# A change to a kernel

A Trainium2 kernel in Tile. Each change is traced through the code before it is run; then its result is given, and at the end why.

## The inputs

From the reference program:

~~~python
D_MODEL = 1024
BATCH = 1
SEQ = 256
DEPTH = 2
GRID_W = 64
NA_HEADS = 8
NA_HEAD_DIM = 64
NA_WIN_R = 8
NA_WIN_C = 16
NA_W = NA_HEADS * NA_HEAD_DIM
MLA_HEADS = 4
MLA_Q_RANK = 384
MLA_KV_RANK = 256
MLA_NOPE = 128
MLA_ROPE = 64
MLA_V = 128
MLA_QK = MLA_NOPE + MLA_ROPE
MLA_W = MLA_HEADS * MLA_V
GQA_HEADS = 8
GQA_KV_HEADS = 2
GQA_HEAD_DIM = 64
GQA_WINDOW = 128
GQA_Q_W = GQA_HEADS * GQA_HEAD_DIM
GQA_KV_W = GQA_KV_HEADS * GQA_HEAD_DIM
BLOCK = 128
N_BRANCH = 3
D_FF = 2816
CONV_W = 3
ROPE_THETA = 10000.0
EPS = 1e-6
NEG_INF = -1e30
IN_SPLITS = (3 * NA_W, MLA_Q_RANK, MLA_KV_RANK, MLA_ROPE, GQA_Q_W, 2 * GQA_KV_W, N_BRANCH * D_MODEL)
IN_W = 3 * NA_W + MLA_Q_RANK + MLA_KV_RANK + MLA_ROPE + GQA_Q_W + 2 * GQA_KV_W + N_BRANCH * D_MODEL
CTX_LEN = 256
HEAD_DIM = 64
ATTN_DIM = D_MODEL // 2
N_Q_HEADS = ATTN_DIM // HEAD_DIM
N_KV_HEADS = N_Q_HEADS // 4
Q_PER_KV = N_Q_HEADS // N_KV_HEADS
KV_DIM = N_KV_HEADS * HEAD_DIM
GMLP_DIM = D_MODEL - ATTN_DIM
def setup_inputs(seed=0):
    out = dict(first_inputs(seed))
    for name, value in second_inputs(seed + 1).items():
        if name != "x":
            out[name + "_2"] = value
    return out
def setup_inputs(seed=0):
    import zlib
    import numpy as np
    out = dict(_drawn_inputs(seed))
    spreads = {}
    factors = {'norm1_g': 2.704,
     'b_gate': 8.0,
     'na_rpb': 3.493,
     'mla_qa_g': 8.0,
     'mla_kva_g': 6.903,
     'gqa_sink': 8.0,
     'norm1_g_2': 4.273,
     'q_norm_g_2': 8.0,
     'k_norm_g_2': 8.0,
     'gmlp_norm_g_2': 6.998,
     'b_spatial_2': 7.148,
     'norm2_g_2': 2.85}
    for name, (base, spread) in spreads.items():
        noise = np.random.default_rng([zlib.crc32(name.encode()), seed]).standard_normal(out[name].shape)
        drawn = base * np.exp(spread * noise) if base else spread * noise
        out[name] = __import__('jax').numpy.asarray(drawn.astype(out[name].dtype))
    for name, factor in factors.items():
        out[name] = (out[name] * factor).astype(out[name].dtype)
    return out
~~~

## The kernel

This version passes the check below. Parts that the changes do not touch are left out, as marked.

~~~python
import math
from contextlib import ExitStack, nullcontext
from functools import partial
import numpy as np
import concourse.bass as bass
import concourse.tile as tile
from concourse import mybir
from concourse.masks import make_identity
F32 = mybir.dt.float32
F32R = mybir.dt.float32r
I32 = mybir.dt.int32
AF = mybir.ActivationFunctionType
ALU = mybir.AluOpType
AX = mybir.AxisListType
PSUM = bass.MemoryType.PSUM
P = 128
D = 1024
T = 256
TE = T + 2
KD = D // P
L = 2
EPS = 1e-6
NEG = -1e30
FF = 2816
KF = FF // P
EARLY = 2
NT = 6
NT2 = 4
NKF = 5
NP = 4
PACT = (False, False, False, False)
PIN = (True, True, True, True)
WV2 = (0.4, 1.0)
NMR = 2
MOFF = 200
PIPE = 1
WV = (0.35, 0.9, 0.4)
R1 = ((0.0, 1.0, 0.0, 1.0), (0.0, 1.0, 0.0, 1.0))
R2 = (1.0, 1.0, 2.0)
SWAP16 = [i ^ 16 for i in range(32)]
def program(tc, A, out, stop=None):
    nc = tc.nc
    V, S, G, PE = nc.vector, nc.scalar, nc.gpsimd, nc.tensor
    count = [0]
    def mk(pool, shape, dtype=F32, tag=None, bufs=None):
        count[0] += 1
        kw = {} if bufs is None else {"bufs": bufs}
        return pool.tile(shape, dtype, tag=tag, name=f"{tag}_{count[0]}", **kw)
    top = ExitStack()
    with top:
        cp = top.enter_context(tc.tile_pool(name="cp", bufs=1))
        up = top.enter_context(tc.tile_pool(name="up", bufs=8))
        wp = top.enter_context(tc.tile_pool(name="wp", bufs=5))
        sp = top.enter_context(tc.tile_pool(name="sp", bufs=4))
        pa = top.enter_context(tc.tile_pool(name="pa", bufs=4, space=PSUM))
        pss = top.enter_context(tc.tile_pool(name="pss", bufs=2, space=PSUM))
        pst = top.enter_context(tc.tile_pool(name="pst", bufs=1, space=PSUM))
        pso = top.enter_context(tc.tile_pool(name="pso", bufs=1, space=PSUM))
        def acc():
            return mk(pa, [P, 512], tag="acc")
        def small(shape, dtype=F32, tag="sm", bufs=4):
            return mk(sp, shape, dtype, tag=tag, bufs=bufs)
        def u8(shape, dtype=F32):
            return mk(up, shape, dtype, tag="u8")
        xx = mk(cp, [P, KD, 2 * T], tag="xx")
        def const(key, pool=cp):
            t = mk(pool, list(A[key].shape), tag="c_" + key, bufs=1)
            nc.sync.dma_start(t, A[key])
            return t
        par1 = const("par1")
        for k in range(0, KD, 2):
            nc.sync.dma_start(xx[:, k : k + 2, 0:T], A["xT"][:, k : k + 2, :])
        ident = mk(cp, [P, P], tag="ident")
        make_identity(nc, ident)
        ones = mk(cp, [P, P], tag="ones")
        V.memset(ones, 1.0)
        mhalf = mk(cp, [P, 16], tag="mhalf")
        V.memset(mhalf, -0.5)
        last_lo, pin = [None], [None]
        def load_w(ap, *cuts, by_piece=False):
            raw = mk(wp, [P, 2048], tag="raw", bufs=3)
            if not by_piece:
                nc.sync.dma_start(raw[:, : cuts[-1]], ap)
            pieces, a = [], 0
            for b in cuts:
                if by_piece:
                    nc.sync.dma_start(raw[:, a:b], ap[:, a:b])
                hi = mk(wp, [P, 1024], F32R, tag="hi")
                lo = mk(wp, [P, 1024], F32R, tag="lo")
                S.copy(hi[:, : b - a], raw[:, a:b])
                with tc.issue_after(pin[0].ins) if pin[0] is not None else nullcontext():
                    last_lo[0] = V.tensor_sub(lo[:, : b - a], raw[:, a:b], hi[:, : b - a].bitcast(F32))
                pieces.append((hi, lo))
                a = b
            tick()
            return pieces
        def mm3(ps, a, b, start, stop):
            PE.matmul(ps, a[0], b[0], start=start, stop=False)
            PE.matmul(ps, a[0], b[1], start=False, stop=False)
            return PE.matmul(ps, a[1], b[0], start=False, stop=stop)
        def at(pair, *ix):
            return pair[0][ix], pair[1][ix]
        def mm_w(ps, piece, c0, kts, x, start=True, stop=True):
            for k in range(kts):
                c = c0 + k * P
                ins = mm3(ps, at(piece, slice(None), slice(c, c + P)), x(k), start and k == 0, stop and k == kts - 1)
            return ins
        def mm_pair(pss2, pieces, x, order=range(KD), late=2):
            for part in (order[: KD - late], order[KD - late :]):
                for ps, piece in zip(pss2, pieces):
                    for k in part:
                        mm3(ps, at(piece, slice(None), slice(k * P, k * P + P)), x(k), k == order[0], k == order[-1])
        def split(src, hi, lo, scale=None):
            if scale is None:
                S.copy(hi, src)
                return V.tensor_sub(lo, src, hi.bitcast(F32))
            else:
                S.activation(hi, src, AF.Copy, scale=scale)
                return V.scalar_tensor_tensor(lo, src, scale, hi.bitcast(F32), op0=ALU.mult, op1=ALU.subtract)
        def rsqrt(src, shape, scale, eps):
            n = int(np.prod(shape[1:]))
            kw = {"bufs": 2} if n > 8 else {}
            big = "L" if n > 8 else ""
            v = small(shape, tag="rs_v" + big, **kw)
            V.tensor_scalar(v, src, scale, eps, op0=ALU.mult, op1=ALU.add)
            y = small(shape, tag="rs_y" + big, **kw)
            G.tensor_tensor(y, v, mhalf[:, :n] if len(shape)==2 else mhalf[:, :n].rearrange('p (a b) -> p a b', b=shape[2]), op=ALU.pow)
            return y
        def rows_of(col, row):
            ps = mk(pso, [P, 512], tag="o")
            for b in range(2):
                dg = mk(sp, [P, P], tag="diag", bufs=2)
                last = V.tensor_scalar_mul(dg, ident, col[:, b : b + 1])
                PE.matmul(ps[:, b * P : (b + 1) * P], ones, dg, start=True, stop=True)
            S.copy(row, ps[:, 0:T])
            return last
        def square_sum(pool, bufs, srcs, scales=None):
            total = mk(pool, [P, T], tag="nt", bufs=bufs)
            for k, src in enumerate(srcs):
                dst = total if k == 0 else mk(pool, [P, T], tag="nt", bufs=bufs)
                S.activation(dst, src, AF.Square, scale=1.0 if scales is None else scales[:, k : k + 1])
                if k:
                    V.tensor_add(total, total, dst)
            return total
        def col_sums(*totals):
            ps = mk(pso, [P, 512], tag="o")
            for i, total in enumerate(totals):
                for b in range(2):
                    o = 4 * i + 2 * b
                    PE.matmul(ps[:, o : o + 2], total[:, b * P : (b + 1) * P], ones[:, 0:2], start=True, stop=True)
            return ps[:, 0 : 4 * len(totals) : 2]
        def rms_cols(total, dim):
            return rsqrt(col_sums(total), [P, 2], 1.0 / dim, EPS)
        glob = {}
        frow = mk(cp, [P, 3, T], tag="frow")
        csil = mk(cp, [P, 2, D], tag="csil")
        mods = [[mk(cp, [P, KD, 2], tag=f"mods{l}{i}") for i in range(6)] for l in range(L)]
        for t in mods[1][2:]:
            V.memset(t, 0.0)
        def silu_rows():
            th = u8([P, 2, D])
            nc.sync.dma_start(csil, A["cvec"])
            for i in range(2):
                S.activation(th[:, i, :], csil[:, i, :], AF.Tanh, scale=0.5)
                V.tensor_scalar(th[:, i, :], th[:, i, :], 1.0, 0.5, op0=ALU.add, op1=ALU.mult)
                V.tensor_mul(csil[:, i, :], csil[:, i, :], th[:, i, :])
        def mod_tasks():
            for l in range(L):
                for m in range(48):
                    part = small([P, 2], tag="mpart", bufs=2)
                    for half in range(2):
                        w = mk(cp, [P, 512], tag="mraw", bufs=NMR)
                        nc.sync.dma_start(w, A["w_mod"][l, m, half])
                        for i in range(2 if l == 0 or m < 16 else 1):
                            junk = mk(cp, [P, 512], tag="mjunk", bufs=1)
                            V.tensor_tensor_reduce(out=junk, in0=w, in1=csil[:, i, half * 512 : half * 512 + 512],
                                                   op0=ALU.mult, op1=ALU.add, scale=1.0,
# ... lines 178 to 182 left out
        def mod_step():
            with tc.high_priority(offset=-MOFF), tc.issue_after(last_lo[0].ins):
                next(mod, None)
        def tick():
            mod_state[1] += mod_state[2]
            while mod_state[1] >= 1.0:
                mod_state[1] -= 1.0
                mod_state[0] += 1
                mod_step()
        def mod_until(n):
            while mod_state[0] < n:
                mod_state[0] += 1
                mod_step()
        def mod_rate(r):
            mod_state[2] = r
        def stream():
            return u8([P, KD, TE], F32R), u8([P, KD, TE], F32R)
        def cut(s):
            return slice(s * T, (s + 1) * T)
        def mod_rows(pool, bufs, row, a, sh, s, h):
            for k in range(KD):
                t = mk(pool, [P, T], tag="nt", bufs=bufs)
                V.scalar_tensor_tensor(t, xx[:, k, cut(s)], a[:, k, s : s + 1], row, op0=ALU.mult, op1=ALU.mult)
                hi, lo = h[0][:, k, 0:T], h[1][:, k, 0:T]
                S.activation(hi, t, AF.Identity, bias=sh[:, k, s : s + 1])
                V.scalar_tensor_tensor(lo, t, sh[:, k, s : s + 1], hi.bitcast(F32), op0=ALU.add, op1=ALU.subtract)
        def raw_shift(sh, s, e):
            b = sh[:, :, s].unsqueeze(2).to_broadcast([P, KD, TE - T])
            S.copy(e[0][:, :, T:], b)
            V.tensor_sub(e[1][:, :, T:], b, e[0][:, :, T:].bitcast(F32))
        def raw_tile(a, s, e, k):
            return split(xx[:, k, cut(s)], e[0][:, k, 0:T], e[1][:, k, 0:T], a[:, k, s : s + 1])
        def scale_of(md, g, i):
            a = mk(cp, [P, KD, 2], tag="modA", bufs=3)
            V.scalar_tensor_tensor(a, md[i], 1.0,
                                   g.unsqueeze(2).to_broadcast([P, KD, 2]), op0=ALU.add, op1=ALU.mult)
            return a
        def run(gen):
            for _ in gen:
                pass
        def chain(*gens):
            for g in gens:
                yield from g
        def weave(main, side, ratio):
            due = 0.0
            for _ in main:
                due += ratio
                while due >= 1.0:
                    next(side, None)
                    due -= 1.0
            run(side)
        def pipelined(steps):
            held = {}
            for i in range(len(steps) + PIPE):
                if i < len(steps):
                    held[i] = steps[i][0]()
                if i >= PIPE:
                    steps[i - PIPE][1](held.pop(i - PIPE))
                    yield
        def softmax_tail(p, src, bias, scale=1.0, sink=None, on_act=False):
            sm = small([P, 1], tag="sum")
            S.activation(p, src, AF.Exp, bias=bias, scale=scale, accum_out=sm)
            if sink is not None:
                e = small([P, 1], tag="esink", bufs=3)
                S.activation(e, sink, AF.Exp, bias=bias)
                s2 = small([P, 1], tag="sum2", bufs=3)
                V.tensor_add(s2, sm, e)
                sm = s2
            r = small([P, 1], tag="rsum")
            V.reciprocal(r, sm)
            if on_act:
                S.activation(p, p, AF.Copy, scale=r)
            else:
                V.tensor_scalar_mul(p, p, r)
            return p
        def transposed(pool, p, n):
            pt = mk(pool, [P, n, P], tag="ptS", bufs=4)
            ps = mk(pst, [P, 512], tag="pt")
            for k in range(n):
                PE.transpose(ps[:, k * P : (k + 1) * P], p[:, k * P : (k + 1) * P], ident)
            S.copy(pt, ps[:, : n * P].rearrange("p (k q) -> p k q", q=P))
            return pt
        def heads_out(po, pts, v, n):
            for k in range(n):
                for i in range(2):
                    PE.matmul(po[64 * i : 64 * i + 64, :], v(k, i), pts[i][:, k, :], start=k == 0, stop=k == n - 1)
        def rope(z, dst, C, Sg, pool, bufs):
            n = z.shape[-1]
            sw = mk(pool, [P, n], tag="nt", bufs=bufs)
            V.stream_shuffle(sw, z, SWAP16)
            t = mk(pool, [P, n], tag="nt", bufs=bufs)
            V.tensor_mul(t, z, C)
            V.tensor_mul(sw, sw, Sg)
            V.tensor_add(dst, t, sw)
        def block1():
            with ExitStack() as st:
                kp = st.enter_context(tc.tile_pool(name="b1", bufs=2))
                def accumulate(total, src, k, scales=None):
                    dst = total if k == 0 else mk(kp, [P, T], tag="nt", bufs=NT)
                    S.activation(dst, src, AF.Square, scale=1.0 if scales is None else scales[:, k : k + 1])
                    if k:
                        V.tensor_add(total, total, dst)
                def pair8():
                    return u8([P, KD, T], F32R), u8([P, KD, T], F32R)
                def half4():
                    t = u8([P, 2, 4, T], F32R)
                    return t[:, 0], t[:, 1]
                def norm(g):
                    e, h = pair8(), pair8()
                    total = mk(kp, [P, T], tag="nt", bufs=NT)
                    for k in range(KD):
                        x = xx[:, k, 0:T]
                        split(x, e[0][:, k, :], e[1][:, k, :], g[:, k : k + 1])
                        sq = total if k == 0 else mk(kp, [P, T], tag="nt", bufs=NT)
                        S.activation(sq, x, AF.Square)
                        if k:
                            V.tensor_add(total, total, sq)
                    row = mk(kp, [P, T], tag="row")
                    last = rows_of(rms_cols(total, D), row)
                    if PIN[0]:
                        pin[0] = last
                    for k in range(KD):
                        t = mk(kp, [P, T], tag="nt", bufs=NT)
                        V.scalar_tensor_tensor(t, xx[:, k, 0:T], g[:, k : k + 1], row, op0=ALU.mult, op1=ALU.mult)
                        split(t, h[0][:, k, :], h[1][:, k, :])
                    return e, h, row
                for l in range(L):
                    pr = par1[:, l, :]
                    n1g, n2g = pr[:, 0:8], pr[:, 8:16]
                    bgate, qag, kvag = pr[:, 16:40], pr[:, 40:43], pr[:, 43:45]
                    cw, cb, sink = pr[:, 45:177], pr[:, 177:221], pr[:, 221:229]
                    def wi(c):
                        return load_w(A["w_in"][l, c], 1024, 2048)
                    def ztile(piece, x, tag=None):
                        ps = acc()[:, :T] if tag is None else mk(pss, [P, 512], tag="s")[:, :T]
                        mm_w(ps, piece, 0, KD, lambda k: at(x, slice(None), k, slice(None)))
                        return ps
                    def zpair(w, x):
                        ps = [acc()[:, :T] for _ in range(2)]
                        mm_pair(ps, w, lambda k: at(x, slice(None), k, slice(None)))
                        return ps
                    mod_rate(R1[l][0])
                    w0 = load_w(A["w_in"][l, 0], 1024, 2048, by_piece=l == 0)
                    if l == 0:
                        ropec, gmask = const("rope", kp), const("gmask", kp)
                        C, Sg = ropec[:, 0, :], ropec[:, 1, :]
                        glob["fing"], glob["par2"] = const("fing"), const("par2")
                    hb = small([P, 24], tag="hb", bufs=2)
                    V.tensor_scalar_mul(hb, bgate, 0.5)
                    e, h, row = norm(n1g)
                    cz, mg = xx[:, 0:5, T:], xx[:, :, T:]
                    pe = mk(kp, [P, 3, T], tag="pe", bufs=1)
                    qpe, kpe = pe[:, 0:2, :], pe[:, 2, :]
                    for c in range(3):
                        w = wi(c) if c else w0
                        first = zpair(w, e) if c == 0 else None
                        for mi in range(2):
                            j = 2 * c + mi
                            if c < EARLY:
                                V.tensor_mul(cz[:, j, :], first[mi] if first else ztile(w[mi], e), row)
                            elif j < 5:
                                S.copy(cz[:, j, :], ztile(w[mi], h))
                            else:
                                rope(ztile(w[mi], h), kpe, C, Sg, kp, NT)
                    def latent_norm(lo, hi, g):
                        dst = half4()
                        lrow = mk(kp, [P, T], tag="row")
                        rows_of(rms_cols(square_sum(kp, NT, [cz[:, j, :] for j in range(lo, hi)]), P * (hi - lo)), lrow)
                        for j in range(lo, hi):
                            t = mk(kp, [P, T], tag="nt", bufs=NT)
                            V.scalar_tensor_tensor(t, cz[:, j, :], g[:, j - lo : j - lo + 1], lrow, op0=ALU.mult, op1=ALU.mult)
                            split(t, dst[0][:, j - lo, :], dst[1][:, j - lo, :])
                        return dst
                    cq = latent_norm(0, 3, qag)
                    ckv = latent_norm(3, 5, kvag)
                    def na_qk(dst, c0, scale):
                        for c in range(2):
                            w = wi(c0 + c)
                            for mi in range(2):
                                ps = ztile(w[mi], h)
                                split(ps, dst[0][:, 2 * c + mi, :], dst[1][:, 2 * c + mi, :], scale)
                            yield
                    def na_v(nav):
                        for c in range(2):
                            w = wi(7 + c)
                            for b in range(2):
                                ps = acc()[:, :T]
                                for k in range(KD):
                                    mm3(ps, at(h, slice(None), k, slice(b * P, (b + 1) * P)),
                                        at(w[k // 4], slice(None), slice(k % 4 * T, k % 4 * T + T)), k == 0, k == KD - 1)
                                S.copy(nav[:, b, c * T : (c + 1) * T], ps)
                            yield
                    def gqa_proj(gq, gk, gv):
                        for c in range(2):
                            w = wi(9 + c)
                            for mi in range(2):
                                qz = mk(kp, [P, T], tag="nt", bufs=NT)
                                S.activation(qz, ztile(w[mi], h), AF.Copy, scale=0.125)
                                rope(qz, qz, C, Sg, kp, NT)
                                split(qz, gq[0][:, 2 * c + mi, :], gq[1][:, 2 * c + mi, :])
                            yield
                        w = wi(11)
                        kz = mk(kp, [P, T], tag="nt", bufs=NT)
                        rope(ztile(w[0], h), kz, C, Sg, kp, NT)
# ... lines 387 to 402 left out
                    sc_mla = 192.0 ** -0.5
                    w = load_w(A["w_uq0"][l], 768, 1536)
                    xq = lambda k: at(cq, slice(None), k, slice(None))
                    xkv = lambda k: at(ckv, slice(None), k, slice(None))
                    for j in range(4):
                        ps = acc()[:, :T]
                        mm_w(ps, w[j // 2], j % 2 * 384, 3, xq)
                        S.activation(qn[:, j, :], ps, AF.Copy, scale=sc_mla)
                    w = load_w(A["w_uq1"][l], 768)
                    for j in range(2):
                        ps = acc()[:, :T]
# ... lines 414 to 416 left out
                        rope(qz, qpe[:, j, :], C, Sg, kp, NT)
                    w = load_w(A["w_ukv"][l], 1024, 2048)
                    for j in range(4):
                        ps = acc()[:, :T]
# ... lines 421 to 428 left out
                    def y_out(ps, y, j):
                        split(ps, y[0][:, j, :], y[1][:, j, :])
                    def mla_attn(y):
                        hold = {}
                        def front(j, b):
                            r0, bs = 64 * (j % 2), slice(b * P, (b + 1) * P)
                            ps = mk(pss, [P, 512], tag="s")[:, :T]
                            PE.matmul(ps, qn[:, j, bs], kn[:, j, :], start=True, stop=False)
                            PE.matmul(ps, qpe[r0 : r0 + 64, j // 2, bs], kpe[r0 : r0 + 64, :], start=False, stop=True)
                            nm = small([P, 1], tag="nm")
                            V.tensor_reduce(nm, ps, axis=AX.X, op=ALU.max, negate=True)
                            return softmax_tail(mk(kp, [P, T], tag="p", bufs=NP), ps, nm, on_act=PACT[1])
                        def back(p, j, b):
                            hold[b] = transposed(kp, p, 2)
                            if b == 1:
                                po = mk(pso, [P, 512], tag="o")[:, :T]
                                for c in range(2):
                                    for k in range(2):
                                        PE.matmul(po[:, c * P : (c + 1) * P], mv[:, k, j * P : (j + 1) * P], hold[c][:, k, :],
                                                  start=k == 0, stop=k == 1)
                                y_out(po, y, j)
                        return pipelined([(partial(front, j, b), partial(back, j=j, b=b)) for j in range(4) for b in range(2)])
                    def scores(q, k, rs, j, kj, b):
                        ps = mk(pss, [P, 512], tag="s")[:, :T]
                        mm3(ps, at(q, rs, j, slice(b * P, (b + 1) * P)), at(k, rs, kj, slice(None)), True, True)
                        return ps
                    def heads(front, back):
                        return pipelined([(partial(front, j, i, b), partial(back, j=j, i=i, b=b))
                                          for j in range(4) for b in range(2) for i in range(2)])
                    def head_back(y, v, hold):
                        def back(p, j, i, b):
                            if i == 0 and b == 0:
                                hold["po"] = mk(pso, [P, 512], tag="o")[:, :T]
                            hold[i] = transposed(kp, p, 2)
                            if i == 1:
                                heads_out(hold["po"][:, b * P : (b + 1) * P], hold, lambda k, i: v(k, j, i), 2)
                                if b == 1:
                                    y_out(hold["po"], y, j)
                        return back
                    def na_attn(y):
                        hold = {}
                        def front(j, i, b):
# ... lines 471 to 480 left out
                            V.tensor_scalar_mul(nm, mx, -1.0)
                            return softmax_tail(s2, s2, nm, on_act=PACT[2])
                        return heads(front, head_back(y, lambda k, j, i: nav[:, k, (2 * j + i) * 64 : (2 * j + i) * 64 + 64], hold))
                    def gqa_attn(y, gq, gk, gv):
                        def front(j, i, b):
                            hd = j + 4 * i
                            ps = scores(gq, gk, slice(64 * i, 64 * i + 64), j, 0, b)
                            s2 = mk(kp, [P, T], tag="p", bufs=NP)
                            mx = small([P, 1], tag="mx")
                            V.tensor_tensor_reduce(out=s2, in0=ps, in1=gmask[:, b, :], op0=ALU.add, op1=ALU.max,
                                                   scale=1.0, scalar=NEG, accum_out=mx)
                            nm = small([P, 1], tag="nm")
                            V.tensor_scalar(nm, mx, sink[:, hd : hd + 1], -1.0, op0=ALU.max, op1=ALU.mult)
                            return softmax_tail(s2, s2, nm, sink=sink[:, hd : hd + 1], on_act=PACT[0])
                        return heads(front, head_back(y, lambda k, j, i: gv[:, k, 64 * i : 64 * i + 64], {}))
                    def merge(br, y, mg, first):
                        xy = lambda k: at(y, slice(None), k, slice(None))
                        w = None
                        for c in range(4):
                            wg = wi(12 + 4 * br + c)
                            gt = mk(kp, [P, 2, T], tag="gt")
                            for mi in range(2):
                                j = 8 * br + 2 * c + mi
                                S.activation(gt[:, mi, :], ztile(wg[mi], h), AF.Tanh, scale=0.5, bias=hb[:, j : j + 1])
                            yield
                            if c % 2 == 0:
                                w = load_w(A["w_br"][l, br, c // 2], 1024, 2048)
                            for mi in range(2):
                                ps = acc()[:, :T]
                                mm_w(ps, w[c % 2], mi * 512, 4, xy)
                                g, m = gt[:, mi, :], mg[:, 2 * c + mi, :]
                                if first:
                                    V.scalar_tensor_tensor(m, g, 1.0, ps, op0=ALU.add, op1=ALU.mult)
                                else:
                                    V.scalar_tensor_tensor(g, g, 1.0, ps, op0=ALU.add, op1=ALU.mult)
                                    G.tensor_add(m, m, g)
                            yield
                    if l == 0:
                        silu_rows()
                    mod_rate(R1[l][1])
                    yg, naq, nak = half4(), half4(), half4()
                    weave(gqa_attn(yg, gq, gk, gv), chain(na_qk(naq, 3, 0.125), na_qk(nak, 5, 1.0), na_v(nav)), WV[0])
                    ym = half4()
                    weave(mla_attn(ym), merge(2, yg, mg, True), WV[1])
                    yn = half4()
                    weave(na_attn(yn), merge(1, ym, mg, False), WV[2])
                    run(merge(0, yn, mg, False))
                    mh = pair8()
                    for j in range(KD):
                        split(mg[:, j, :], mh[0][:, j, :], mh[1][:, j, :], 0.5)
                    for c in range(4):
                        w = load_w(A["w_out"][l, c], 1024, 2048)
                        first = zpair(w, mh) if c == 0 else None
                        for mi in range(2):
                            j = 2 * c + mi
                            V.tensor_add(xx[:, j, 0:T], xx[:, j, 0:T], first[mi] if first else ztile(w[mi], mh))
                    if stop == f"mix{l}":
                        return
                    w0 = load_w(A["w_up"][l, 0], 1024, 2048)
                    e, h, row = norm(n2g)
                    f = []
                    def conv(ps, t):
                        y = mk(kp, [P, T], tag="p", bufs=4)
                        S.activation(y, ps, AF.Identity, scale=cw[:, 44 + t : 45 + t], bias=cb[:, t : t + 1])
                        V.scalar_tensor_tensor(y[:, 1:T], ps[:, 0 : T - 1], cw[:, t : t + 1], y[:, 1:T], op0=ALU.mult, op1=ALU.add)
                        V.scalar_tensor_tensor(y[:, 0 : T - 1], ps[:, 1:T], cw[:, 88 + t : 89 + t], y[:, 0 : T - 1], op0=ALU.mult, op1=ALU.add)
                        return y
                    mod_rate(R1[l][2])
                    for j in range(KF):
                        if j % 4 == 0:
                            f.append(half4())
                        w = load_w(A["w_up"][l, j], 1024, 2048) if j else w0
                        y = []
                        first = zpair(w, e) if j == 0 else None
                        for mi in range(2):
                            ps = first[mi] if first else ztile(w[mi], e if j < EARLY else h, "s" if j % 3 == 2 else None)
                            if j < EARLY:
                                u = mk(kp, [P, T], tag="nt", bufs=NT)
                                V.tensor_mul(u, ps, row)
                                ps = u
                            y.append(conv(ps, mi * KF + j))
                        a, g = y
                        S.activation(g, g, AF.Gelu_apprx_tanh)
                        V.tensor_mul(a, a, g)
                        split(a, f[-1][0][:, j % 4, :], f[-1][1][:, j % 4, :])
                    mod_rate(R1[l][3])
                    if l == L - 1:
                        mod_until(32)
                        nc.sync.dma_start(xx[:, :, T:], A["ctxT"])
                    for m in range(KD):
                        ps = acc()[:, :T]
                        for half in range(2):
                            w = load_w(A["w_down"][l, m, half], 768, 1408)
                            for i, (k0, kn_) in enumerate(((0, 6), (6, 5))):
                                k0 += half * 11
                                glob["last_mm"] = mm_w(ps, w[i], 0, kn_, lambda k: at(f[(k0 + k) // 4], slice(None), (k0 + k) % 4, slice(None)),
                                     start=k0 == 0, stop=k0 == 17)
                        V.tensor_add(xx[:, m, 0:T], xx[:, m, 0:T], ps)
                        if l == L - 1:
                            accumulate(frow[:, 0, :], xx[:, m, 0:T], m)
                            accumulate(frow[:, 1, :], xx[:, m, 0:T], m, glob["fing"])
                            if m == 0:
                                for k in range(KD):
                                    accumulate(frow[:, 2, :], xx[:, k, T:], k)
                                rows_of(rms_cols(frow[:, 2, :], D), frow[:, 2, :])
                                a1 = scale_of(mods[0], glob["par2"][:, 0, 0:8], 1)
                                hc = stream()
                                mod_rows(kp, NT, frow[:, 2, :], a1, mods[0][0], 1, hc)
                                al = mk(cp, [P, KD, 2], tag="modA", bufs=3)
                                V.tensor_mul(al, a1, glob["fing"].unsqueeze(2).to_broadcast([P, KD, 2]))
                    if stop == f"ffn{l}":
                        return
                e = stream()
                raw_shift(mods[0][0], 0, e)
                wk = load_w(A["w_in2"][0, 2], 1024, 2048)
                for k in range(KD):
                    raw_tile(al, 0, e, k)
                glob["start"] = hc, e, al, wk
        def final_rows():
            ps = col_sums(frow[:, 0, :], frow[:, 1, :])
            v = small([P, 4], tag="fv", bufs=1)
            V.tensor_scalar_add(v[:, 0:2], ps[:, 0:2], D * EPS)
            V.scalar_tensor_tensor(v[:, 2:4], v[:, 0:2], EPS, ps[:, 2:4], op0=ALU.mult, op1=ALU.add)
            r = rsqrt(v, [P, 4], 1.0 / D, 0.0)
            last = rows_of(r[:, 2:4], frow[:, 1, :])
            if PIN[1]:
                pin[0] = last
            rows_of(r[:, 0:2], frow[:, 0, :])
        def block2():
            with ExitStack() as st:
                kp = st.enter_context(tc.tile_pool(name="b2", bufs=2, reuse_waits="tile"))
                mod_rate(R2[0])
                axial = const("axial", kp)
                sel2 = const("sel2", kp)
                LAT, CTX, BOTH = slice(0, T), slice(T, 2 * T), slice(0, 2 * T)
                def u8p():
                    return u8([P, 4, 512], F32R), u8([P, 4, 512], F32R)
                def tmp():
                    return mk(kp, [P, 512], tag="kf", bufs=NKF)
                def half(pairs, k, cols):
                    t = pairs[k // 4]
                    return t[0][:, k % 4, cols], t[1][:, k % 4, cols]
                def add_square(total, s, k):
                    dst = total if k == 0 else mk(kp, [P, T], tag="nt", bufs=NT2)
                    S.activation(dst, xx[:, k, cut(s)], AF.Square)
                    if k:
                        V.tensor_add(total, total, dst)
                def total_tile():
                    return mk(kp, [P, T], tag="tot", bufs=2)
                def mm_x(ps, piece, x, n):
                    mm_w(ps[:, 0:n], piece, 0, KD, lambda k: at(x, slice(None), k, slice(0, n)))
                def finish(ps, row, dst, func):
                    b = small([P, 1], tag="shb")
                    S.copy(b, ps[:, T : T + 1])
                    V.tensor_mul(dst, ps[:, 0:T], row)
                    S.activation(dst, dst, func, bias=b)
                lat = None
                for l in range(L):
                    last = l == L - 1
                    pr = glob["par2"][:, l, :]
                    n1g, n2g = pr[:, 0:8], pr[:, 8:16]
                    qg, kg, gng = pr[:, 16:18], pr[:, 18:20], pr[:, 68:72]
                    md = mods[l]
                    N = T if last else 2 * T
                    NB = N // P
# ... lines 646 to 652 left out
                    def tables(g):
                        tab = mk(kp, [P, 2, T], tag="tabs", bufs=1)
                        for s in range(2):
                            V.tensor_scalar_mul(tab[:, s, :], axial[:, s, :], g[:, s : s + 1])
                        return tab
                    def head_rms(z, nb):
                        n = nb * P
                        sq = tmp()
                        S.activation(sq[:, :n], z[:, :n], AF.Square)
                        po = mk(pso, [P, 512], tag="o")
                        for b in range(nb):
                            PE.matmul(po[:, 2 * b : 2 * b + 2], sq[:, b * P : (b + 1) * P], sel2, start=True, stop=True)
                        return rsqrt(po[:, 0 : 2 * nb].rearrange("p (a b) -> p a b", b=2), [P, nb, 2], 1.0 / 64, EPS)
                    def rot(z, tab, n, g):
                        rope(z[:, 0:T], z[:, 0:T], tab[:, 0, :], tab[:, 1, :], kp, NT2)
                        if n > T:
                            S.activation(z[:, T:n], z[:, T:n], AF.Copy, scale=g[:, 0:1])
# ... lines 670 to 673 left out
                    def z_lat(piece, z):
                        ps = acc()
                        mm_x(ps, piece, e, TE)
                        finish(ps, row_l, z[:, LAT], AF.Identity)
                    def z_lat2(w, zz):
                        ps = [acc(), acc()]
                        mm_pair([p[:, 0:TE] for p in ps], w, lambda k: at(e, slice(None), k, slice(0, TE)))
                        return lambda: [finish(p, row_l, z[:, LAT], AF.Identity) for p, z in zip(ps, zz)]
                    def z_ctx(piece, z):
                        ps = acc()
                        mm_x(ps, piece, hc, T)
                        S.copy(z[:, CTX], ps[:, 0:T])
                    def k_done(kf):
                        rk = head_rms(kf, 4)
                        rot(kf, tables(kg), 512, kg)
                        po = mk(pso, [P, 512], tag="o")
                        for b in range(4):
                            kb = mk(kp, [P, 2, 64], tag="kb", bufs=1)
                            V.tensor_copy(kb, rk[:, b, :].unsqueeze(2).to_broadcast([P, 2, 64]))
                            PE.matmul(po[:, b * P : (b + 1) * P], kb.rearrange("p a b -> p (a b)"), ident, start=True, stop=True)
                        V.tensor_mul(kf, kf, po)
                        split(kf, *kk)
                    def v_done(vt):
                        ps = mk(pst, [P, 512], tag="pt")
                        for b in range(4):
                            PE.transpose(ps[:, b * P : (b + 1) * P], vt[:, b * P : (b + 1) * P], ident)
                        S.copy(vv, ps.rearrange("p (k q) -> p k q", q=P))
                    def q_done(j, z):
                        V.tensor_scalar_mul(sc[:, j, 0:NB, :], head_rms(z, NB), 0.125)
                        rot(z, qtab, N, qg)
                        split(z[:, :N], q[0][:, j, full], q[1][:, j, full])
                    if l == 0:
# ... lines 706 to 712 left out
                        done = z_lat2(wk, zs)
                        wq = load_w(A["w_in2"][l, 0], 1024, 2048)
                        done()
                        for i in range(2):
# ... lines 717 to 724 left out
                    else:
# ... lines 726 to 728 left out
                        ins = rows_of(rms_cols(tot[0], D), row_l)
                        if PIN[2]:
                            pin[0] = ins
                        done = z_lat2(wk, zs)
                        wq = load_w(A["w_in2"][l, 0], 1024, 2048)
                        qtab = tables(qg)
                        done()
# ... lines 736 to 748 left out
                    if l == 0:
                        for k in range(KD):
                            V.scalar_tensor_tensor(xx[:, k, LAT], xx[:, k, LAT], glob["fing"][:, k : k + 1], frow[:, 0, :], op0=ALU.mult, op1=ALU.mult)
                    w = load_w(A["w_in2"][l, 1], 1024, 2048)
                    for mi in range(2):
                        z = tmp()
# ... lines 755 to 759 left out
                    for c in range(2):
                        w = load_w(A["w_in2"][l, 5 + c], 1024, 2048)
                        for b in range(NB):
                            ps = acc()[:, :T]
# ... lines 764 to 781 left out
                    def u_tasks():
                        for c in range(2):
                            w = load_w(A["w_in2"][l, 3 + c], 1024, 2048)
                            for mi in range(2):
                                ps = acc()
                                for s in streams:
                                    mm_x(ps[:, cut(s)], w[mi], (hl, hc)[s], T)
                                S.activation(u[:, 2 * c + mi, full], ps[:, full], AF.Gelu_apprx_tanh)
                                yield
                    gm = []
                    def mix_tasks():
                        gm[:] = u8p()
                        for g in range(4):
                            ps = acc()[:, :N]
                            for b in range(NB):
                                PE.matmul(ps[:, b * P : (b + 1) * P], vg[:, b, g * P : (g + 1) * P], wsT[:, g, :], start=True, stop=True)
                            t = tmp()
                            V.scalar_tensor_tensor(t[:, :N].rearrange("p (a b) -> p a b", b=P), ps.rearrange("p (a b) -> p a b", b=P),
# ... lines 800 to 805 left out
                    def attn():
                        hold = {}
                        def front(j, side, i, b):
                            rs, bb, nk = slice(64 * i, 64 * i + 64), 2 * side + b, (512, T)[side]
                            ps = mk(pss, [P, 512], tag="s")[:, :nk]
                            mm3(ps, at(q, rs, j, slice(bb * P, (bb + 1) * P)), at(kk, rs, slice(side * T, 512)), True, True)
                            nm = small([P, 1], tag="nm")
                            V.tensor_reduce(nm, ps, axis=AX.X, op=ALU.max, negate=True)
                            s = sc[:, j, bb, i : i + 1]
                            nm2 = small([P, 1], tag="nm2")
                            V.tensor_mul(nm2, nm, s)
                            return softmax_tail(tmp()[:, :nk], ps, nm2, scale=s, on_act=PACT[3])
                        def back(p, j, side, i, b):
                            if i == 0 and b == 0:
                                hold["po"] = mk(pso, [P, 512], tag="o")[:, :T]
                            n = (4, 2)[side]
                            hold[i] = transposed(kp, p, n)
                            if i == 1:
                                heads_out(hold["po"][:, b * P : (b + 1) * P], hold,
                                          lambda k, i: vv[:, 2 * side + k, 64 * i : 64 * i + 64], n)
                                if b == 1:
                                    split(hold["po"], ya[0][:, j, cut(side)], ya[1][:, j, cut(side)])
                        return pipelined([(partial(front, j, s, i, b), partial(back, j=j, side=s, i=i, b=b))
                                          for j in range(4) for s in streams for b in range(2) for i in range(2)])
                    def update(m, ps, i, cols):
                        for s in range(cols.start // T, cols.stop // T):
                            V.scalar_tensor_tensor(xx[:, m, cut(s)], ps[:, s * T - cols.start : s * T - cols.start + T],
                                                   md[i][:, m, s : s + 1], xx[:, m, cut(s)], op0=ALU.mult, op1=ALU.add)
                    mod_until(80)
                    def out_half(part, x, use, by_stream=False):
                        for c in range(2):
                            w = load_w(A["w_out2"][l, part, c], 1024, 2048)
                            if part == 0 and c == 1:
                                glob["w1"] = load_w(A["w_ff1"][l, 0], 1024, 2048)
                            for cols in [cut(s) for s in streams] if by_stream and c else [full]:
                                for mi in range(4):
                                    ps = acc()[:, : cols.stop - cols.start]
                                    mm_w(ps, w[mi // 2], mi % 2 * 512, 4, lambda k: at(x, slice(None), k, cols))
                                    use(4 * c + mi, ps, cols)
                                    yield
                    def gate(m, ps, cols):
                        update(m, ps, 2, cols)
# ... lines 848 to 850 left out
                    else:
                        run(u_tasks())
                    mod_rate(R2[1])
                    ya = u8p()
                    weave(attn(), fill, WV2[l])
                    def products(ap, x, cols_list, use, first=None):
                        w = ap if isinstance(ap, list) else load_w(ap, 1024, 2048)
                        for cols in cols_list:
                            if first:
# ... lines 860 to 868 left out
                    sides = [cut(s) for s in streams]
                    a2 = scale_of(md, n2g, 4)
                    es = [stream() for s in streams]
                    tot = [total_tile() for s in streams]
                    for s in streams:
                        raw_shift(sh2, s, es[s])
                    def mixed(m, ps, cols):
                        update(m, ps, 2, cols)
                        for s in range(cols.start // T, cols.stop // T):
                            raw_tile(a2, s, es[s], m)
                            add_square(tot[s], s, m)
                    run(out_half(0, ya, mixed, True))
                    rows = [frow[:, s, :] for s in streams]
                    for s in streams:
                        ins = rows_of(rms_cols(tot[s], D), rows[s])
                    if PIN[3]:
                        pin[0] = ins
                    if stop == f"att{l}":
                        return
                    mod_rate(R2[2])
                    for qq in range(4):
                        r8 = [u8p(), u8p()]
                        for c in range(4):
                            w = load_w(A["w_ff1"][l, 4 * qq + c], 1024, 2048) if qq + c else glob["w1"]
                            for s in streams:
                                first = [acc(), acc()] if qq == 0 and c == 0 else None
# ... lines 895 to 914 left out
                        def down(mi, ps, cols):
                            m = 2 * c + mi
                            update(m, ps, 5, cols)
                            if end and last:
                                nc.sync.dma_start(out[:, m, :], xx[:, m, LAT])
                            elif end:
                                for s in range(cols.start // T, cols.stop // T):
                                    if s == 0:
                                        raw_tile(al, 0, lat[0], m)
                                    add_square(tot[s], s, m)
                        for c in range(4):
                            if c == 3 and end and not last:
                                w2 = load_w(A["w_ff2"][l, qq, c], 1024, 2048)
                                wk = load_w(A["w_in2"][l + 1, 2], 1024, 2048)
                            else:
                                w2 = None
# ... lines 931 to 939 left out
def chunks(w, width):
    k, m = w.shape
    return np.ascontiguousarray(w.reshape(k // P, P, m // width, width).transpose(2, 1, 0, 3)).reshape(m // width, P, -1)
def tiles_of(w, n):
    k, m = w.shape
    t = w.reshape(k // P, P, m // (n * P), n, P).transpose(2, 1, 3, 0, 4)
    return np.ascontiguousarray(t).reshape(m // (n * P), P, -1)
def cols(v):
    return v.reshape(-1, P).T
def lay(a):
# ... lines 950 to 957 left out
    zc = np.concatenate([
# ... lines 959 to 961 left out
        np.arange(3008, 6080)])
    z = [a["w_in"][l][:, zc] for l in range(L)]
    o["w_in"] = np.stack([np.concatenate([tiles_of(w[:, :1792], 2), chunks(w[:, 1792:2304], 256), tiles_of(w[:, 2304:], 2)]) for w in z])
    qc = np.concatenate([np.arange(192 * h, 192 * h + 128) for h in range(4)])
    pc = np.concatenate([192 * h + 128 + perm for h in range(4)])
# ... lines 967 to 973 left out
    uc = np.concatenate([np.concatenate([j * P + np.arange(P), FF + j * P + np.arange(P)]) for j in range(KF)])
    o["w_up"] = np.stack([tiles_of(a["w_up"][l][:, uc], 2) for l in range(L)])
    o["w_down"] = np.stack([np.stack([chunks(a["w_down"][l][i * 1408 : (i + 1) * 1408], 128) for i in range(2)], axis=1) for l in range(L)])
    sink = lambda l: np.repeat(a["gqa_sink"][l][None, :], P, axis=0)
# ... lines 978 to 998 left out
    inv = (np.float32(10000.0) ** (-np.arange(16, dtype=f4) / f4(16))).astype(f4)
    row, col = (np.arange(T) // 64).astype(f4), (np.arange(T) % 64).astype(f4)
    ang = np.concatenate([row[:, None] * inv, row[:, None] * inv, col[:, None] * inv, col[:, None] * inv], axis=1)
    o["axial"] = np.concatenate([table(ang)] * 2, axis=0)
    i, j = np.arange(P)[:, None, None] + P * np.arange(2)[None, :, None], np.arange(T)[None, None, :]
# ... lines 1004 to 1023 left out
def build(nc, arrays, stop=None):
    A = {k: nc.dram_tensor(f"in_{k}", list(v.shape), F32, kind="ExternalInput").ap() for k, v in arrays.items()}
    out = nc.dram_tensor("out_0_dram", [P, KD, T], F32, kind="ExternalOutput").ap()
    with tile.TileContext(nc) as tc:
        program(tc, A, out, stop)
def kernel(**inputs):
    import concourse.bacc as _bacc
    from concourse.bass_utils import run_bass_kernel_spmd as _run
    arrays = lay({k: np.asarray(v) for k, v in inputs.items()})
    nc = _bacc.Bacc("TRN2", target_bir_lowering=False, num_devices=1)
    build(nc, arrays)
    r = _run(nc, [{f"in_{k}": v for k, v in arrays.items()}], core_ids=[0])
    got = np.asarray(r.results[0]["out_0_dram"])
    return np.ascontiguousarray(got.transpose(2, 1, 0).reshape(1, T, D))
~~~

## The check

Each version is built for the chip and then run in the instruction-level simulator with its race detector on. The run must end, and the outputs must be finite and agree with the reference within bounds. A version can fail by a data race, a semaphore race, a deadlock, NaN or inf, wrong values, a read of memory that it has not written, or a refusal by the build. The simulator fills memory that was never written with NaN and refuses most reads of bytes that still belong to an earlier tile. Tile gives a tile its slot at its first write; tiles of one tag take their slots in the order in which the code first writes them, while other ready work may be reordered; a deadlock over slots is found when the kernel is built. The race detector takes semaphore waits and drains, with what follows from them, as order. Queue order serves between TensorE's matmuls and transposes, except in the row-tile case below; on another engine it does not order a compute instruction's write after an earlier compute instruction's read, whatever the distance. It also counts as data races, when nothing orders them, two engines on one PSUM bank and 32-partition quadrant, reads included; two matmuls from different row tiles of one tiling mode into one bank and quadrant; and two Pool instructions in which different Q7 cores both read or both write the same 16 partitions, the cores being counted from each operand's start partition. A wait on an engine's compute instruction covers its earlier compute instructions. Most reads of SBUF or PSUM bytes last written under another tensor's name are refused, padding included.

## Change 1, to the kernel above

~~~diff
--- before.py
+++ after.py
@@ -28,15 +28,15 @@
 NT2 = 4
 NKF = 5
 NP = 4
-PACT = (False, False, False, False)
-PIN = (True, True, True, True)
-WV2 = (0.4, 1.0)
+PACT = (True, False, False, False)
+PIN = (False, True, True, False)
+WV2 = (0.44, 1.41)
 NMR = 2
 MOFF = 200
 PIPE = 1
-WV = (0.35, 0.9, 0.4)
-R1 = ((0.0, 1.0, 0.0, 1.0), (0.0, 1.0, 0.0, 1.0))
-R2 = (1.0, 1.0, 2.0)
+WV = (0.3, 1.37, 0.24)
+R1 = ((0.0, 1.05, 0.05, 1.0), (0.25, 1.0, 0.0, 0.03))
+R2 = (0.89, 1.55, 3.23)
 SWAP16 = [i ^ 16 for i in range(32)]
 def program(tc, A, out, stop=None):
     nc = tc.nc
@@ -76,6 +76,8 @@
         V.memset(ones, 1.0)
         mhalf = mk(cp, [P, 16], tag="mhalf")
         V.memset(mhalf, -0.5)
+        warm = mk(cp, [P, 16], tag="warm")
+        S.activation(warm, mhalf, AF.Square)
         last_lo, pin = [None], [None]
         def load_w(ap, *cuts, by_piece=False):
             raw = mk(wp, [P, 2048], tag="raw", bufs=3)
@@ -287,7 +289,7 @@
                 def half4():
                     t = u8([P, 2, 4, T], F32R)
                     return t[:, 0], t[:, 1]
-                def norm(g):
+                def norm(g, ap):
                     e, h = pair8(), pair8()
                     total = mk(kp, [P, T], tag="nt", bufs=NT)
                     for k in range(KD):
@@ -301,11 +303,12 @@
                     last = rows_of(rms_cols(total, D), row)
                     if PIN[0]:
                         pin[0] = last
+                    w1 = load_w(ap, 1024, 2048)
                     for k in range(KD):
                         t = mk(kp, [P, T], tag="nt", bufs=NT)
                         V.scalar_tensor_tensor(t, xx[:, k, 0:T], g[:, k : k + 1], row, op0=ALU.mult, op1=ALU.mult)
                         split(t, h[0][:, k, :], h[1][:, k, :])
-                    return e, h, row
+                    return e, h, row, w1
                 for l in range(L):
                     pr = par1[:, l, :]
                     n1g, n2g = pr[:, 0:8], pr[:, 8:16]
@@ -329,12 +332,12 @@
                         glob["fing"], glob["par2"] = const("fing"), const("par2")
                     hb = small([P, 24], tag="hb", bufs=2)
                     V.tensor_scalar_mul(hb, bgate, 0.5)
-                    e, h, row = norm(n1g)
+                    e, h, row, w1 = norm(n1g, A["w_in"][l, 1])
                     cz, mg = xx[:, 0:5, T:], xx[:, :, T:]
                     pe = mk(kp, [P, 3, T], tag="pe", bufs=1)
                     qpe, kpe = pe[:, 0:2, :], pe[:, 2, :]
                     for c in range(3):
-                        w = wi(c) if c else w0
+                        w = (w0, w1)[c] if c < 2 else wi(c)
                         first = zpair(w, e) if c == 0 else None
                         for mi in range(2):
                             j = 2 * c + mi
@@ -537,7 +540,7 @@
                     if stop == f"mix{l}":
                         return
                     w0 = load_w(A["w_up"][l, 0], 1024, 2048)
-                    e, h, row = norm(n2g)
+                    e, h, row, w1 = norm(n2g, A["w_up"][l, 1])
                     f = []
                     def conv(ps, t):
                         y = mk(kp, [P, T], tag="p", bufs=4)
@@ -549,7 +552,7 @@
                     for j in range(KF):
                         if j % 4 == 0:
                             f.append(half4())
-                        w = load_w(A["w_up"][l, j], 1024, 2048) if j else w0
+                        w = load_w(A["w_up"][l, j], 1024, 2048) if j > 1 else (w0, w1)[j]
                         y = []
                         first = zpair(w, e) if j == 0 else None
                         for mi in range(2):
~~~

### Trace

**1. Hunks in order.**
- Constants: `PACT[0]` True; `PIN[0]` and `PIN[3]` False; new `WV2`, `WV`, `R1`, `R2`. These touch the GQA softmax scaling engine, the edges on `lo`, the interleaving of generators, and the places of modulation steps.
- `warm`: a `[P, 16]` tile in `cp`, written by ScalarE from `mhalf`.
- `norm(g, ap)`: `w1 = load_w(ap, 1024, 2048)` between `rows_of` and the second `k` loop; tags `raw` (3), `hi` (5), `lo` (5).
- Caller one: `w1` is `w_in[l, 1]`, picked by `(w0, w1)[c] if c < 2 else wi(c)`.
- Caller two: `w1` is `w_up[l, 1]`, picked by `(w0, w1)[j]` for `j` of 0 and 1.

**2. `PACT[0]`.** Is `S.activation(p, p, AF.Copy, scale=r)` legal and ordered? The Trainium skill's ScalarE page gives scale as an immediate or a per-partition pointer operand, and `r` is `[P, 1]`. The page on activation tables says the functions take this regardless of table. The order is: `V.tensor_tensor_reduce` writes `s2`; ScalarE runs Exp into it with `accum_out=sm`; ScalarE makes `e`; VectorE adds and does `V.reciprocal(r, sm)`; ScalarE scales `p`. The scaling reads `r`, so its wait on VectorE follows the Exp's completion, which VectorE waited for through `sm`. The Exp-to-scale dependency on one engine is therefore covered without queue order. `PE.transpose` then reads `p` after ScalarE's final write. The slot of `rsum` (4) is next written by VectorE; its last reader is now ScalarE, a tracked accessor of that tile. The arithmetic is the same product.

**3. `PIN`.** `pin` begins as `[None]`. With `PIN[0]` False it stays None through block 1, and `load_w` takes `nullcontext()`. Could `.ins` be taken of None? The guard `if pin[0] is not None` excludes it. `final_rows` sets it under `PIN[1]`; skipping `PIN[3]` leaves an older VectorE instruction there. An edge to an older instruction cannot by itself make a cycle, and the edges carry no data dependency: the `lo` subtraction still reads `raw` and `hi`.

**4. `warm`.** `mhalf` is wholly written by `V.memset(mhalf, -0.5)`, before the read, under its own name. ScalarE writes all 16 columns of `warm`, and nobody reads it. The later Pool read of `mhalf` in `rsqrt` is read against read in SBUF. The growth is 64 bytes per partition; a full space total cannot be formed because tiles of block 1 stand in omitted lines.

**5. Slots of `hi` and `lo` at the first norm.** `w0` takes two of five, `w1` two more: four held. `c = 0` runs `zpair(w0, e)`, `c = 1` runs `ztile(w1[mi], e)`, and `c = 2` calls `wi(2)`, whose first piece takes the fifth slot and whose second waits for `w0[0]`. Its readers are the `c = 0` matmuls, earlier in the code and needing only `w0` and `e`. Those matmuls need no later piece. `raw`: two in use out of three, each freed by its own copies and subtractions.

Does anything inside `norm` before `zpair` wait on a later weight? `h` is made by `V.scalar_tensor_tensor` and `split`, without weights. No cycle arises.

**6. Second norm.** Before it, `w_out` chunk 3 has been consumed in code order. `w0` and `w1` again hold four. `j = 0` uses `w0`, `j = 1` uses `w1`, `j = 2` loads anew, and `j = 21` loads chunk 21. `(w0, w1)[j]` is evaluated only for 0 and 1. The shapes remain 2048 columns cut at 1024. The name `w1` is rebound by the second call before `j = 1`, so no stale weight is used.

**7. Ticks added by the moved loads.** Might a step read `csil` before `silu_rows`? For `l = 0` the rate `R1[0][0]` is 0.0 through the first norm and projections, and `silu_rows()` precedes `mod_rate(R1[l][1])`. The rate 0.25 applies only at `l = 1`. `last_lo[0]` is assigned inside `load_w` before `tick()`. The body of `mod_tasks` is partly left out; its visible inputs are `w` and `csil`.

**8. Are modulation steps finished before their readers?** There are 192 steps; steps 0–95 serve layer 0. `mod_until(32)` precedes the use of `mods[0][0]` and `mods[0][1]`, which need 32. `mod_until(80)` precedes attention in block 2; md 4 of layer 0 needs 80, md 5 needs 96, and layer 1's first two need 128. `mods[1][2:]` are preset to zero, so an early read would be silent: are steps 160–175 done before `scale_of(md, n2g, 4)` at `l = 1`? At `l = 0` the FFN has at least 15 `w_ff1` loads at rate 3.23, about 48 steps. Surplus calls hit `next(mod, None)`. The silent-zero question is likely closed, but these loads alone do not show it.

**9. First weave, 0.3.** `gqa_attn` yields 16 times, giving four or five calls according to rounding, and `run(side)` finishes the six. At 0.35 there were five during the loop. `nak` is first written on the third call, near yield 10 instead of 9, so its `u8` slot is asked for later. Main reads `gq, gk, gv`; side writes `naq, nak, nav`. The main's `s`, `o`, `pt` banks are separate from the side's `acc`.

**10. Second and third weave.** At 1.37 `mla_attn` yields 8, and the eight yields of `merge` are reached by yield 6. `merge` writes `mg`, whose columns overlap `cz`; `cz` was read earlier in code by `latent_norm`, an order Tile tracks on `xx`. Weights: `w[1]` held plus two of `wg` make three of five. `ym` is first written at yield 2 under either ratio. At 0.24, `na_attn` yields 16 and three calls fall inside; the rest follow. `merge(1, ym, ...)` needs `ym`, complete before that weave.

**11. Block 2 weaves.** At `l = 0`, `attn` yields 32; 0.44 gives 14 calls against 12. `ya` is first written at yield 4, when only one call has run under both ratios. `gm` takes its slots in `mix_tasks`. The lines building `fill` are omitted, so its exact order is undecided here; printed generators write `u`, `gm` and `xx`, while `attn` reads `q`, `kk`, `vv`, `sc`. At `l = 1`, 1.41 only brings the fill earlier. Shared `kf` tiles (5) have short lives: `attn` holds one across a step, `mix_tasks` one at a time.

**12. Weighing.** No printed line gives a fault. The riskiest new access is the early `w1` load, which holds four of five `hi`/`lo` slots; it is closed by `zpair(w, e)` and the `c = 1` `ztile` needing no further piece before they release theirs. The remaining doubt is slot pressure in `u8` and `kf` under the new ratios, where some lines are omitted. The forecast is that the version passes.

Verdict before the run: it passes the check (chance of passing: 89 in 100).

### Result

The version passed the check.

## Why change 1 passed

A near version read memory that it had not written, or went out of bounds:

~~~text
RuntimeError: Attempt to read data for sbuf tensor csil_8_98 (id: 13) accessed memory that's uninitialized
~~~

From that version to this one:

~~~diff
--- before.py
+++ after.py
@@ -29,13 +29,13 @@
 NKF = 5
 NP = 4
-PACT = (False, False, False, False)
+PACT = (True, False, False, False)
 PIN = (False, True, True, False)
-WV2 = (0.39, 1.36)
+WV2 = (0.44, 1.41)
 NMR = 2
 MOFF = 200
 PIPE = 1
-WV = (0.35, 1.1, 0.28)
-R1 = ((0.33, 1.05, 0.05, 1.0), (0.25, 1.0, 0.0, 0.03))
-R2 = (0.89, 2.13, 3.23)
+WV = (0.3, 1.37, 0.24)
+R1 = ((0.0, 1.05, 0.05, 1.0), (0.25, 1.0, 0.0, 0.03))
+R2 = (0.89, 1.55, 3.23)
 SWAP16 = [i ^ 16 for i in range(32)]
 def program(tc, A, out, stop=None):
~~~

The easiest place to break was the background modulation work. Each step reads `csil` through `in1=csil[:, i, half * 512 : half * 512 + 512]`, and `csil` is filled only by `silu_rows()`, whose first instruction is `nc.sync.dma_start(csil, A["cvec"])`. Steps are issued by `tick()` inside `load_w`, and `silu_rows()` comes after the first projections of layer 0. Tile orders accesses as the code traces them, so a read traced before any write has no writer to wait for.

Here `R1[0][0]` is 0.0, so `mod_rate(R1[l][0])` adds nothing on those loads, including the new one in `norm`. The line `mod_rate(R1[l][1])` follows `silu_rows()`, so the first step comes after the fill.

The near version has 0.33 there. Counted from zero (the start value of `mod_state` is in left-out lines), its ticks reach 0.33, 0.66, 0.99 and 1.32, so the fourth load issues a step. Six loads are printed before `silu_rows()` (three of `w_in`, then `w_uq0`, `w_uq1`, `w_ukv`), apart from those in `gqa_proj`. The message names `csil_8_98` as uninitialized, which is that read. The other constants that differ act after `silu_rows()` or do not decide when `csil` is read. The deciding rule, that memory must be written before it is read, is the check's; the order comes from the code. Chip behaviour: not run.

The trace in hindsight. Step 7 decided it: it asked whether a step might read `csil` before `silu_rows`, and closed it with the 0.0 rate and the later `mod_rate(R1[l][1])`. The near version's message confirms that question.

Step 9 is false in "four or five calls according to rounding": 16 yields at 0.3 add to 4.8, so four calls run in the loop, and `run(side)` finishes the remaining two.

Step 12 named the early `w1` load as the riskiest access, though step 7 held the sharper one. The pass settles the doubts over slots in `u8` and `kf` and over the omitted `fill` for this build and simulator only. Step 8's count of 192 steps rests on yields in left-out lines of `mod_tasks`; step 11 left the order of `fill` open.

To carry over. When a change alters the rate at which load calls issue background work, count the ticks up to the line that first fills each buffer that work reads. A nonzero rate before that line can trace a read with no earlier write.
